# A change to a kernel

A Trainium2 kernel in raw Bass. Each change is traced through the code before it is run; then its result is given, and at the end why.

## The inputs

From the reference program:

~~~python
D_MODEL = 1024
BATCH = 1
SEQ = 512
DEPTH = 1
HEAD_DIM = 64
ATT_WIDTH = D_MODEL // 2
RWKV_WIDTH = D_MODEL - ATT_WIDTH
ATT_HEADS = ATT_WIDTH // HEAD_DIM
RWKV_HEADS = RWKV_WIDTH // HEAD_DIM
MIX_WIDTH = ATT_WIDTH + RWKV_WIDTH
DILATED_PATTERNS = ((128, 1), (512, 4), (2048, 16))
DECAY_LORA = 64
AAA_LORA = 64
GATE_LORA = 128
SHIFT_WIDTH = 3 * RWKV_WIDTH + DECAY_LORA + AAA_LORA + GATE_LORA
IN_WIDTH = 3 * ATT_WIDTH + SHIFT_WIDTH
PEER_N_KEYS = 128
PEER_N_EXPERTS = PEER_N_KEYS * PEER_N_KEYS
PEER_HEADS = 8
PEER_KEY_DIM = 256
PEER_TOPK = 16
PEER_TOKEN_BLOCK = 128
NORM_EPS = 1e-6
LNX_EPS = 64e-5
MASK_VALUE = -1e30
RET_W = 3 * D_MODEL // 8
RET_HEADS = RET_W // HEAD_DIM
HGRN_W = 3 * D_MODEL // 8
HGRN_HEADS = HGRN_W // HEAD_DIM
HGRN_DK = HEAD_DIM
GLA_W = D_MODEL // 4
GLA_HEADS = GLA_W // HEAD_DIM
GLA_DK = HEAD_DIM // 2
GLA_QK = GLA_HEADS * GLA_DK
GLA_GATE_RANK = 16
GLA_TAU = 16.0
D_MIX = RET_W + HGRN_W + GLA_W
CHUNK = 64
ROPE_BASE = 10000.0
def setup_inputs(seed=0):
    out = dict(first_inputs(seed))
    for name, value in second_inputs(seed + 1).items():
        if name != "x":
            out[name + "_2"] = value
    return out
def setup_inputs(seed=0):
    import zlib
    import numpy as np
    out = dict(_drawn_inputs(seed))
    spreads = {}
    factors = {'norm1_g': 4.017,
     'q_norm_g': 8.0,
     'k_norm_g': 8.0,
     'w_decay_up': 6.894,
     'k_k': 3.93,
     'k_a': 3.237,
     'lnx_g': 8.0,
     'lnx_b': 8.0,
     'norm2_g': 8.0,
     'peer_w_query': 3.061,
     'peer_sub_keys1': 3.006,
     'peer_sub_keys2': 3.229,
     'peer_u': 3.38,
     'peer_v': 3.004,
     'norm_mix_2': 5.812,
     'norm_ffn_2': 6.405,
     'ret_norm_2': 8.0,
     'hgrn_norm_2': 8.0,
     'gla_ba_2': 8.0,
     'gla_norm_2': 8.0,
     'router_group_b_2': 8.0,
     'router_expert_b_2': 34.868,
     'norm_final_2': 8.861}
    for name, (base, spread) in spreads.items():
        noise = np.random.default_rng([zlib.crc32(name.encode()), seed]).standard_normal(out[name].shape)
        drawn = base * np.exp(spread * noise) if base else spread * noise
        out[name] = jnp.asarray(drawn.astype(out[name].dtype))
    for name, factor in factors.items():
        out[name] = (out[name] * factor).astype(out[name].dtype)
    return out
~~~

## The kernel

This version passes the check below. Parts that the changes do not touch are left out, as marked.

~~~python
from contextlib import ExitStack
import math
import numpy as np
import concourse.bass as bass
from concourse import mybir
ALU = mybir.AluOpType
ACT = mybir.ActivationFunctionType
AX = mybir.AxisListType
F32 = mybir.dt.float32
F32R = mybir.dt.float32r
I32 = mybir.dt.int32
U32 = mybir.dt.uint32
P = 128
S = 512
TT = S // P
D = 1024
KD = D // P
HD = 64
# ... lines 19 to 25 left out
MOE_RING = 2
# ... lines 27 to 41 left out
RC = 64
# ... lines 43 to 93 left out
class Core:
    def __init__(self, nc, dram, ctx):
        self.nc, self.dram, self.ctx = nc, dram, ctx
        self.names = {}
        self.bank = [ctx.enter_context(nc.psum_tensor(f"bank{i}", [P, S], F32)) for i in range(8)]
    def sb(self, name, shape, dt=F32, ctx=None, side=None):
        n = self.names[name] = self.names.get(name, 0) + 1
        name = name if n == 1 else f"{name}_{n}"
        return (ctx or self.ctx).enter_context(self.nc.sbuf_tensor(name, shape, dt, side=side))
    def sems(self, ctx, *names):
        found = [ctx.enter_context(self.nc.semaphore(n)) for n in names]
        self.clear(found)
        return found if len(found) > 1 else found[0]
    def clear(self, sems):
        with self.nc.Block() as block:
            @block.sync
            def _(sp):
                for s in sems:
                    sp.sem_clear(s)
# ... lines 113 to 127 left out
RING = 3
class WeightRing:
    def __init__(self, core, items):
        self.core, self.items, self.issued = core, items, 0
        self.memory = ExitStack()
        self.slots = core.sb("weight_slots", [P, RING, KD * S], ctx=self.memory, side="right")
        self.loaded = [core.ctx.enter_context(core.nc.semaphore(f"weight_loaded{i}")) for i in range(RING)]
# ... lines 135 to 150 left out
            def _(sp):
                for i in range(max(0, self.issued - RING), self.issued):
                    self.arrived(sp, i)
# ... lines 154 to 160 left out
    core.x = core.sb("x", [P, KD, S])
    core.vec = core.sb("vec", [P, NVEC])
    core.ident = core.sb("ident", [P, P])
    core.ones = core.sb("ones", [P, P])
    core.headones = core.sb("headones", [P, P])
    core.cond = core.sb("cond", [P, 2 * KD])
    core.mod = core.sb("mod", [P, 12 * KD])
    core.gain = core.sb("gain", [P, 4 * KD])
    core.dispatched = nc.dram_tensor("dispatched", (MOE_TILES * MOE_T, D), F32, kind="Internal").ap()
    core.answered = nc.dram_tensor("answered", (MOE_TILES * MOE_T, D), F32, kind="Internal").ap()
# ... lines 171 to 176 left out
            def _(sp):
                sp.dma_start(core.vec[:, :], core.dram["vec"]).then_inc(in_loaded, 16)
                m.load(sp, m.SLOTS)
            @block.scalar
            def _(act):
                act.dma_start(core.ident[:, :], core.dram["ident"]).then_inc(in_loaded, 16)
                act.dma_start(core.ones[:, :], core.dram["ones"]).then_inc(in_loaded, 16)
                act.dma_start(core.headones[:, :], core.dram["headones"]).then_inc(in_loaded, 16)
                act.wait_ge(in_loaded, 64)
                act.activation(core.cond[:, :], core.vec[:, 0:2 * KD], ACT.Silu)
class Modulation:
    SLOTS, SUMS, BANK = 3, 3, 5
    ITEMS, NEEDED = 24, 4
    def __init__(self, core, st):
        self.core, self.issued = core, 0
        self.w = core.sb("mod_w", [P, self.SLOTS, KD, S], ctx=st)
        self.acc = core.sb("mod_acc", [P, self.SUMS, 2, S], ctx=st)
        self.weighed, self.acc_ready, self.summed, self.added = core.sems(st, "mod_weighed", "mod_acc_ready", "mod_summed", "mod_added")
        self.loaded = [core.ctx.enter_context(core.nc.semaphore(f"mod_loaded{i}")) for i in range(self.SLOTS)]
# ... lines 196 to 224 left out
    def finish(self, dve, lo, hi, norms):
        core = self.core
# ... lines 227 to 232 left out
        for j in norms:
            scale = 48 * (j // 2) + 24 * (j % 2) + 8
# ... lines 235 to 242 left out
        def _(sp):
            m.load(sp, m.NEEDED)
            sp.dma_start(core.x[:, :, :], core.dram["xT"].rearrange("(k p) t -> p k t", p=P)).then_inc(x_loaded, 16)
            core.ring.load(sp, 1)
            m.load(sp, m.NEEDED + m.SLOTS)
            core.ring.load(sp, RING)
            sp.wait_ge(x_loaded, 16)
        @block.tensor
        def _(pe):
            for n in range(m.NEEDED):
                m.on_tensor(pe, n)
        @block.vector
        def _(dve):
            for n in range(m.NEEDED):
                m.on_vector(dve, n)
            m.finish(dve, 0, m.NEEDED, [0])
def stage_norm(core, out, gain, shift):
    nc, x, total = core.nc, core.x, core.bank[0]
    with ExitStack() as st:
        rms = core.sb("rms", [P, S], ctx=st)
        squared, summed, rooted, scaled, shifted = core.sems(
# ... lines 264 to 266 left out
            def _(act):
                for k in range(KD):
                    act.activation(out[:, k, :], x[:, k, :], ACT.Square).then_inc(squared, 1)
                act.wait_ge(summed, 1)
                act.activation(rms[:, :], total[:, :], ACT.Sqrt, scale=1.0 / D, bias=1e-6).then_inc(rooted, 1)
                if shift is not None:
                    for k in range(KD):
                        act.wait_ge(scaled, k + 2)
                        act.activation(out[:, k, :], out[:, k, :], ACT.Identity, bias=shift[:, k:k + 1]).then_inc(shifted, 1)
            @block.tensor
            def _(pe):
                for k in range(KD):
                    pe.wait_ge(squared, k + 1)
                    mm = pe.matmul(total[:, :], core.ones[:, :], out[:, k, :], start=k == 0, stop=k == KD - 1)
                mm.then_inc(summed, 1)
            @block.vector
            def _(dve):
                dve.wait_ge(rooted, 1)
                dve.reciprocal(rms[:, :], rms[:, :]).then_inc(scaled, 1)
                dve.wait_ge(scaled, 1)
                for k in range(KD):
                    dve.scalar_tensor_tensor(out=out[:, k, :], in0=x[:, k, :], scalar=gain[:, k:k + 1], in1=rms[:, :],
                                             op0=ALU.mult, op1=ALU.mult).then_inc(scaled, 1)
# ... lines 290 to 298 left out
def stage_project_first(core, first, plan, rhs, m):
    nc, ring = core.nc, core.ring
    units = [(i, kind) + tile for i, (kind, tiles) in enumerate(tiles_of(core, first, plan)) for tile in tiles]
    NB, LAG = 5, 2
    with ExitStack() as st:
        bank_full, emptied = core.sems(st, "bank_full", "act_emptied")
        with nc.Block() as block:
            @block.sync
            def _(sp):
                ring.load(sp, first + len(plan) + RING)
# ... lines 309 to 330 left out
            def _(act):
                for u, (_, kind, f, rows, width, evac) in enumerate(units):
                    act.wait_ge(bank_full, u + 1)
                    evac(act, core.bank[u % NB][0:rows, 0:width], f).then_inc(emptied, 1)
                    m.load(act, m.NEEDED + u + 1 + m.SLOTS)
            @block.vector
            def _(dve):
                for u in range(len(units)):
                    m.on_vector(dve, m.NEEDED + u)
def stage_project(core, first, plan, rhs, only_dve=False):
# ... lines 341 to 366 left out
            def _(sp):
                ring.load(sp, first + len(plan) + RING)
# ... lines 369 to 381 left out
            def _(dve):
                def lower(i, k):
                    c, w = i * KD + k, ring.view(first + i)
                    dve.wait_ge(w_upper, c + 1)
                    dve.tensor_tensor(w_lo[:, c % CH, 0:w.shape[2]], w[:, k, :], w_hi[:, c % CH, 0:w.shape[2]].bitcast(F32),
                                      ALU.subtract).then_inc(w_split, 1)
                by_chunk(dve, lower, lambda f: not on_act(f), dve_emptied)
            @block.gpsimd
            def _(pool):
                for k in range(KD):
                    pool.wait_ge(r_upper, k + 1)
                    pool.tensor_tensor(r_lo[:, k, :], rhs[:, k, :], r_hi[:, k, :].bitcast(F32), ALU.subtract).then_inc(r_split, 1)
# ... lines 394 to 423 left out
def stage_attention(core, qk, v, att):
    nc = core.nc
    with ExitStack() as st:
# ... lines 427 to 442 left out
        sems = core.sems(st, *names)
# ... lines 444 to 447 left out
            def _(sp):
                sp.dma_start(dist[:, :, :], core.dram["dist"]).then_inc(tables, 16)
                sp.dma_start(count[:, :, :], core.dram["count"]).then_inc(tables, 16)
                sp.dma_start(slopes[:, :], core.dram["slopes"]).then_inc(tables, 16)
                rows = core.dispatched.rearrange("(n p) d -> p n d", p=P)
                for n in range(0, rows.shape[1], KD // 2):
                    m = min(KD // 2, rows.shape[1] - n)
                    sp.dma_start(rows[:, n:n + m, :], core.x[:, 0:2 * m, :].rearrange("p k t -> p (k t)").rearrange("p (n d) -> p n d", d=D)).then_inc(slots_filled, 16)
                sp.wait_ge(tables, 48)
        n_fills = -(-(core.dispatched.shape[0] // P) // (KD // 2))
        UNITS = [(h, i) for h in range(2) for i in range(TT)]
        with nc.Fori(0, 4) as pair:
            core.clear(sems)
            with nc.Block() as block:
                @block.gpsimd
                def _(pool):
                    pool.tensor_copy(kn[:, :], flat(qk[:, bass.ds(pair + 4, 1), :])).then_inc(k_staged, 1)
                    pool.tensor_copy(vs[:, :, :], v[:, :, bass.ds(pair * P, P)]).then_inc(v_staged, 1)
                @block.scalar
                def _(act):
# ... lines 468 to 472 left out
                    for h in range(2):
                        act.activation(qn[:, h, :], flat(qk[:, bass.ds(pair, 1), :]), ACT.Copy,
                                       scale=core.headones[:, HD * h:HD * h + 1]).then_inc(q_staged, 1)
# ... lines 476 to 553 left out
            def _(sp):
                sp.wait_ge(slots_filled, 16 * n_fills)
def inputs_to_dram(inputs):
    a = {k: np.asarray(v) for k, v in inputs.items()}
    cols = []
# ... lines 559 to 564 left out
    dram = {"vec": np.concatenate(cols, 1), "xT": a["x"][0].T, "positions": a["positions_2"]}
    for name, src in (("ada_w", "ada_w"), ("ada_w2", "w_ada_2"), ("w_in", "w_in"), ("w_in2", "w_in_2"), ("w_out", "w_out"),
                      ("w_out2", "w_out_2"), ("w_query", "peer_w_query"), ("g_up", "g_up"), ("wa2", "gla_wa2_2")):
        dram[name] = rows(src)
# ... lines 569 to 581 left out
def build(nc, dram, out):
    with ExitStack() as ctx:
        core = Core(nc, dram, ctx)
# ... lines 585 to 587 left out
        core.ring = WeightRing(core, cuts(dram["w_in"], IN1) + cuts(dram["w_out"], [512] * 2)
                               + cuts(dram["w_query"], [512] * 4) + cuts(dram["w_in2"], IN2)
                               + cuts(dram["w_out2"], [512] * 2))
        allocate(core)
        mixed = core.sb("mixed", [P, KD, S])
# ... lines 593 to 595 left out
def first_block(core, first, mixed):
    with ExitStack() as st:
        zr = core.sb("zr", [P, 14, S], ctx=st)
        with ExitStack() as s2:
# ... lines 600 to 602 left out
            with ExitStack() as s3:
# ... lines 604 to 607 left out
                stage_project_first(core, first, [("T", [copy_to(lambda f: qk[:, f, :])] * 4), ("T", [copy_to(lambda f: qk[:, 4 + f, :])] * 4),
                                                  ("N", copy_to(lambda t: v[:, t, :]))], h, m)
                stage_shifted(core, first + 3, h, zr, qk, m)
            stage_attention(core, qk, v, mixed)
        stage_rwkv(core, zr, mixed)
    stage_residual(core, first + 7, mixed, core.mod[:, 16:24])
    stage_peer(core, first + 9, mixed)
def stage_shifted(core, first, h, zr, qk, m):
    nc, ring = core.nc, core.ring
    N = 14
    with ExitStack() as st:
        stay = core.sb("stay", [P, N], ctx=st)
        gains = core.sb("qk_gains", [P, 2], ctx=st)
        sq = core.sb("qk_sq", [P, 2, S], ctx=st)
        stay_ready, gains_ready, bank_full, stayed, left, emptied = core.sems(
            st, "stay_ready", "gains_ready", "bank_full", "stayed", "left", "emptied")
        squared, summed, rooted, inverted, normed = core.sems(st, "squared", "summed", "rooted", "inverted", "normed")
        NQ = 8
        NB = 5
        item = lambda u: m.ITEMS - N + u
        done = m.NEEDED + 12
        with nc.Block() as block:
            @block.sync
            def _(sp):
                ring.load(sp, first + 4)
            @block.tensor
            def _(pe):
                for u in range(N):
                    ring.arrived(pe, first + u // 4)
                    if u >= NB:
                        pe.wait_ge(emptied, u - NB + 1)
                    w = ring.view(first + u // 4)
                    for k in range(KD):
                        mm = pe.matmul(core.bank[u % NB][:, :], w[:, k, (u % 4) * P:(u % 4) * P + P], h[:, k, :],
                                       start=k == 0, stop=k == KD - 1)
                    mm.then_inc(bank_full, 1)
                    if u % 4 == 3 or u == N - 1:
                        pe.wait_ge(bank_full, u + 1)
                        pe.sem_inc(ring.used, 1)
                    if u < NQ:
                        pe.wait_ge(squared, u + 1)
                        if u >= 2:
                            pe.wait_ge(rooted, u - 1)
                        pe.matmul(core.bank[6 + u % 2][:, :], core.headones[:, :], sq[:, u % 2, :], start=True, stop=True).then_inc(summed, 1)
# ... lines 652 to 655 left out
            def _(act):
                def square(j):
                    if j >= 2:
                        act.wait_ge(normed, j - 1)
                    act.activation(sq[:, j % 2, :], qk[:, j, :], ACT.Square).then_inc(squared, 1)
                def root(j):
                    act.wait_ge(summed, j + 1)
                    act.activation(sq[:, j % 2, :], core.bank[6 + j % 2][:, :], ACT.Sqrt, scale=1.0 / HD, bias=1e-6).then_inc(rooted, 1)
# ... lines 664 to 666 left out
                for u in range(N):
# ... lines 668 to 671 left out
                    act.wait_ge(bank_full, u + 1)
                    act.activation(zr[:, u, :], core.bank[u % NB][:, :], ACT.Copy, scale=stay[:, u:u + 1]).then_inc(stayed, 1)
# ... lines 674 to 676 left out
            def _(dve):
# ... lines 678 to 680 left out
                dve.tensor_scalar(gains[:, 0:1], core.col("q_norm_g"), HD ** -0.5, None, ALU.mult).then_inc(gains_ready, 1)
                dve.tensor_copy(gains[:, 1:2], core.col("k_norm_g")).then_inc(gains_ready, 1)
                dve.wait_ge(gains_ready, 2)
                def normalise(j):
                    dve.wait_ge(rooted, j + 1)
                    dve.reciprocal(sq[:, j % 2, :], sq[:, j % 2, :]).then_inc(inverted, 1)
                    dve.wait_ge(inverted, j + 1)
                    dve.scalar_tensor_tensor(out=qk[:, j, :], in0=qk[:, j, :], scalar=gains[:, j // 4:j // 4 + 1], in1=sq[:, j % 2, :],
                                             op0=ALU.mult, op1=ALU.mult).then_inc(normed, 1)
                for u in range(N):
                    if 1 <= u <= NQ:
                        normalise(u - 1)
                    ps = core.bank[u % NB]
                    dve.wait_ge(stayed, u + 1)
                    dve.scalar_tensor_tensor(out=zr[:, u, 1:S], in0=ps[:, 0:S - 1], scalar=core.col("mu_prev", u),
                                             in1=zr[:, u, 1:S], op0=ALU.mult, op1=ALU.add).then_inc(left, 1)
                    dve.wait_ge(left, u + 1)
                    dve.scalar_tensor_tensor(out=zr[:, u, 0:S - 1], in0=ps[:, 1:S], scalar=core.col("mu_next", u),
                                             in1=zr[:, u, 0:S - 1], op0=ALU.mult, op1=ALU.add).then_inc(emptied, 1)
# ... lines 700 to 702 left out
def stage_rwkv(core, zr, mixed):
    nc = core.nc
    R, K, V = 0, 4, 8
    with ExitStack() as st:
        sig = core.sb("decay_sig", [P, 8, S], ctx=st)
        a = core.sb("a", [P, 8, S], ctx=st)
        kk = core.sb("kk", [P, 4, S], ctx=st)
        sel = core.sb("rwkv_cols", [P, 4, 6], ctx=st)
        restart = core.sb("restart", [P, S], ctx=st)
        stage_rwkv_inputs(core, zr, sig, a, kk, sel, restart)
        stage_rwkv_scan(core, zr, sig, a, kk, sel, restart, mixed)
        stage_rwkv_output(core, zr, a, sel, mixed)
def stage_rwkv_inputs(core, zr, sig, a, kk, sel, restart):
    nc = core.nc
# ... lines 717 to 767 stand in the diff
                    dve.tensor_copy(sel[:, :, i], core.col(name, 0, 4))
                dve.tensor_scalar(sel[:, :, 1], core.col("k_a", 0, 4), -1.0, 1.0, ALU.mult, ALU.add)
# ... lines 770 to 780 stand in the diff
    ROUNDS, NC, NL = 8, S // RC, len(RLEVELS)
    lam = NEG_LOG_DECAY
    with ExitStack() as st:
        masks = core.sb("rwkv_masks", [P, 2 * (2 + NL), RC], ctx=st)
        picks = core.sb("rwkv_picks", [P, 6, RC], U32, ctx=st)
        eye = core.sb("rwkv_eye", [P, RC], ctx=st)
        total = core.sb("rwkv_total", [P, NC], ctx=st)
        step = core.sb("rwkv_step", [P, 2, NC], ctx=st)
        held = core.sb("rwkv_held", [P, 2, HD], ctx=st)
        work = core.sb("rwkv_work", [P, 21, S], ctx=st)
        lent = core.ring.slots[:, :, :].rearrange("p r (j t) -> p (r j) t", t=S)
        place = [work[:, i, :] for i in range(21)] + [lent[:, i, :] for i in range(8 * RING)]
        e1, e2, p_at, p_prev, p_inv, alpha, beta, kappa = place[0:8]
# ... lines 794 to 801 left out
        (tables, eyes, summed, raised, ops_dve, ops_pool, turned, turn_out, grams, gram_out, xs_full, xs_out, z_full, z_out, w_full, w_out,
         end_full, end_out, gain_out, u_full, u_out, s_full, state_out, held_out, y_full, y_copied, y_added) = core.sems(
# ... lines 804 to 810 left out
        half_rows = lambda j: slice(HD * j, HD * j + HD)
# ... lines 812 to 830 left out
        with nc.Block() as block:
            @block.sync
            def _(sp):
                sp.dma_start(masks[:, :, :], core.dram["rw_masks"]).then_inc(tables, 16)
                sp.dma_start(picks[:, :, :], core.dram["rw_picks"]).then_inc(tables, 16)
                sp.dma_start(eye[:, :], core.dram["rw_eye"]).then_inc(tables, 16)
                sp.wait_ge(tables, 48)
            @block.vector
            def _(dve):
                def prelude(n, part):
# ... lines 841 to 843 left out
                    if part == 0:
                        dve.tensor_tensor_scan(e1, restart[:, :], decay, 0.0, ALU.mult, ALU.add).then_inc(summed, 1)
# ... lines 846 to 853 left out
                    elif part == 2:
# ... lines 855 to 858 left out
                        dve.tensor_scalar(kappa, a[:, 4 * d + f, :], sel[:, f, 0:1], sel[:, f, 1:2], ALU.mult, ALU.add).then_inc(summed, 1)
                        dve.wait_ge(summed, at + 6)
                        dve.tensor_tensor(kappa, kappa, zr[:, K + f, :], ALU.mult).then_inc(summed, 1)
                    elif part == 3:
                        dve.wait_ge(raised, 4 * n + 1)
                        dve.scalar_tensor_tensor(out=alpha, in0=kk[:, f, :], scalar=-1.0, in1=p_prev, op0=ALU.mult, op1=ALU.mult).then_inc(ops_dve, 1)
# ... lines 865 to 891 left out
                def chain(n, hs):
# ... lines 893 to 908 left out
                    else:
                        dve.wait_ge(u_full, 7 * n + k)
                        dve.tensor_tensor(u_sb[:, mine], U_BANK[:, 0:HD], y0[:, mine], ALU.add).then_inc(u_out, 1)
# ... lines 912 to 961 left out
            def _(pool):
                def rates(n):
# ... lines 964 to 982 left out
            def _(act):
                def decays(n, part):
# ... lines 985 to 991 left out
                    else:
                        act.activation(p_inv, at, ACT.Exp, scale=-sign).then_inc(raised, 1)
                        act.wait_ge(summed, 7 * n + 5)
                        act.activation(step[:, n % 2, 0:NC - 1], step[:, n % 2, 0:NC - 1], ACT.Exp, scale=-0.5 * lam).then_inc(raised, 1)
                def copy_y(n):
                    if n >= 0 and not rev_of(n):
                        act.wait_ge(y_full, n + 1)
                        act.activation(mixed[:, 4 + pair_of(n), :], Y_BANK[:, :], ACT.Copy).then_inc(y_copied, 1)
# ... lines 1000 to 1027 left out
            def _(pe):
# ... lines 1029 to 1150 left out
                    chain(n - 1, 9)
                    for l in range(NL):
                        z_products(n, l)
                        if l < 2:
                            chain(n - 1, 10 + 2 * l)
                        else:
                            y_products(n - 1, range(3 * (l - 2), min(3 * (l - 2) + 3, NC)))
                        w_products(n, l)
                        if l < 2:
                            chain(n - 1, 11 + 2 * l)
                    end_products(n)
                for hs in range(14):
                    chain(ROUNDS - 1, hs)
# ... lines 1164 to 1242 stand in the diff
        def f(eng, psum, t):
            k = 4 * half + t
            return eng.scalar_tensor_tensor(out=x[:, k, :], in0=psum, scalar=gate[:, k:k + 1], in1=x[:, k, :],
                                            op0=ALU.mult, op1=ALU.add)
        return f
    stage_project(core, first, [("T", [evac(0)] * 4), ("T", [evac(1)] * 4)], src, only_dve=True)
def stage_peer(core, first, mixed):
    nc = core.nc
    h2 = mixed
    with ExitStack() as st:
        idx = core.sb("expert_idx", [P, TT, HK], U32, ctx=st)
        gates = core.sb("expert_gate", [P, TT, HK], ctx=st)
        q = core.sb("peer_q", [P, 2 * PEER_HEADS, S], ctx=st)
        stage_norm(core, h2, core.gain[:, 8:16], core.mod[:, 24:32])
        stage_project(core, first, [("T", [copy_to(lambda f, i=i: q[:, 4 * i + f, :])] * 4) for i in range(4)], h2)
# ... lines 1258 to 1260 left out
        stage_peer_experts(core, sc, idx, gates, hN, mixed, q)
def stage_peer_scores(core, q, h2, sc, hN):
    nc, bank = core.nc, core.bank
    with ExitStack() as st:
        keys = core.sb("peer_keys", [P, 2 * N_KEYS], ctx=st)
        keys_loaded, bank_full, act_emptied, dve_emptied = core.sems(st, "keys_loaded", "bank_full", "act_emptied", "dve_emptied")
        units = [("turn", i, g, 0) for i in range(TT) for g in range(2)]
        units += [("score", i, g, half) for i in range(TT) for half in range(2) for g in range(2)]
        def dest(unit):
# ... lines 1270 to 1274 left out
        with nc.Block() as block:
            @block.sync
            def _(sp):
                sp.dma_start(keys[:, :], core.dram["keys"]).then_inc(keys_loaded, 16)
                sp.wait_ge(keys_loaded, 16)
            @block.tensor
            def _(pe):
                for u, (kind, i, g, half) in enumerate(units):
# ... lines 1283 to 1286 left out
                    for j in range(4):
                        out = bank[u % 6][:, j * P:j * P + P]
                        if kind == "turn":
                            mm = pe.transpose(out, h2[:, 4 * g + j, i * P:i * P + P], core.ident[:, :])
# ... lines 1291 to 1293 left out
                    mm.then_inc(bank_full, 1)
            @block.scalar
            def _(act):
                for u in range(0, len(units), 2):
                    act.wait_ge(bank_full, u + 1)
                    act.activation(dest(units[u]), bank[u % 6][:, :], ACT.Copy).then_inc(act_emptied, 1)
            @block.vector
            def _(dve):
                for u in range(1, len(units), 2):
                    dve.wait_ge(bank_full, u + 1)
                    dve.tensor_copy(dest(units[u]), bank[u % 6][:, :]).then_inc(dve_emptied, 1)
class TopKeys:
    LOWEST = -3.0e38
    PARTS = 16
    def __init__(self, core, st, sc, idx, gates, scratch, iota):
        self.sc, self.idx, self.gates, self.iota = sc, idx, gates, iota
        self.step, self.gate, self.near_ready, self.near_raised, self.head_ready = core.sems(
            st, "topk_step", "topk_gate", "near_ready", "near_raised", "head_ready")
        self.steps = 0
        self.row = scratch[:, 0, 0:2 * N_KEYS].rearrange("p (a n) -> p a n", a=2)
# ... lines 1314 to 1323 left out
    def part_of_head(self, dve, g, part):
# ... lines 1325 to 1331 left out
        def gated():
            settled()
            dve.sem_inc(self.gate, 1)
        def first_max(values, v):
            gated()
            for r in range(len(v)):
                do(dve.max(v[r][:, 0:8], values[r]))
        def without(values, v, others):
            gated()
            for r in range(len(v)):
                do(dve.match_replace(others[r], v[r][:, 0:8], values[r], self.LOWEST))
        def first_places(values, v, where):
            gated()
            for r in range(len(v)):
                do(dve.max_index(where[r][:, 0:8], v[r][:, 0:8], values[r]))
        def second_max(others, v):
            gated()
# ... lines 1349 to 1416 left out
def stage_peer_experts(core, sc, idx, gates, hN, scratch, queries):
    nc, bank, x = core.nc, core.bank, core.x
    SLOTS, PAIR = 8, 2
# ... lines 1420 to 1423 left out
    with ExitStack() as st:
# ... lines 1425 to 1434 left out
        slot_free, pool_gate, dotted, gelued, weighed, diagonal, y_copied, y_turned, x_added, iota_loaded = core.sems(st, *names)
        arrived = [core.ctx.enter_context(nc.semaphore(f"rows_arrived{j}")) for j in range(SLOTS)]
        core.clear(arrived)
        with nc.Block() as block:
            @block.sync
            def _(sp):
                sp.dma_start(iota[:, :], core.dram["iota16"]).then_inc(iota_loaded, 16)
                sp.wait_ge(iota_loaded, 16)
# ... lines 1443 to 1481 left out
            def _(act):
# ... lines 1483 to 1490 left out
                for pair in range(N // PAIR):
# ... lines 1492 to 1500 left out
                    for i in range(PAIR):
                        if n >= SLOTS:
                            act.wait_ge(diagonal, n - SLOTS + i + 1)
                        act.activation(weight[:, j + i:j + i + 1], act_out[:, j + i:j + i + 1], ACT.Identity,
                                       scale=gates[:, t, column + i:column + i + 1]).then_inc(weighed, 1)
# ... lines 1506 to 1557 left out
def stage_mixer(core, zt, zg, v, mixed, lent):
    nc, bank = core.nc, core.bank
    NC, NL = S // RC, len(MIX_LEVELS)
# ... lines 1561 to 1567 left out
    with ExitStack() as st:
# ... lines 1569 to 1586 left out
        low, u, turns, restart = mixed[:, 0:3, :], mixed[:, 3:6, :], mixed[:, 6, :], mixed[:, 7, :]
        sq = [zg[:, 0, :], zg[:, 1, :], zg[:, 2, :], zg[:, 9, :], zg[:, 10, :], zg[:, 3, :], zg[:, 4, :], zg[:, 5, :]]
        ROWS = [3, 4, 5, 6, 7, 0, 1, 2]
# ... lines 1590 to 1620 left out
        with nc.Block() as block:
# ... lines 1622 to 1787 left out
            def _(dve):
# ... lines 1789 to 1817 left out
                def merge(g, j):
                    for n in pairs(g):
# ... lines 1820 to 1828 left out
                        else:
# ... lines 1830 to 1832 left out
                            which = columns(picks[:, j, :], m, 1).unsqueeze(1).to_broadcast([P, NC, RC // (2 * m), m])
# ... lines 1834 to 1848 left out
                def scale(j):
                    row = mixed[:, ROWS[j], :]
# ... lines 1851 to 1854 left out
                def gate(j):
                    row = mixed[:, ROWS[j], :]
                    dve.wait_ge(gates_raised, 3)
                    dve.wait_ge(scaled, j + 1)
                    dve.tensor_tensor(row, row, gates[j], ALU.mult).then_inc(gated, 1)
# ... lines 1860 to 2079 left out
def stage_route(core, h, hN, place, weight, expert_row, first_weights):
    nc, bank = core.nc, core.bank
    NR = N_GROUPS + N_EXPERTS
    with ExitStack() as st:
# ... lines 2084 to 2101 left out
        either = core.sb("expert_either", [P, TT, N_EXPERTS], ctx=st)
# ... lines 2103 to 2112 left out
        loaded, scored, h_turned, h_copied, step_sem, g_shifted, g_raised, e_shifted, e_raised, chosen_done, ranked = core.sems(
# ... lines 2114 to 2118 left out
            def _(sp):
                sp.dma_start(w[:, :, :], core.dram["router_w"].rearrange("(k p) n -> p k n", p=P)).then_inc(loaded, 16)
                sp.dma_start(b[:, :], core.dram["router_b"].rearrange("a n -> (a n)").partition_broadcast(P)).then_inc(loaded, 16)
                sp.dma_start(iota[:, :], core.dram["iota16"]).then_inc(loaded, 16)
                sp.dma_start(earlier[:, :], core.dram["earlier"]).then_inc(loaded, 16)
                sp.dma_start(table[:, :], core.dram["dispatch"]).then_inc(loaded, 16)
                sp.wait_ge(loaded, 80)
                first_weights(sp)
# ... lines 2127 to 2150 left out
            def _(act):
                act.wait_ge(g_shifted, 1)
                act.activation(ex[:, :, :], ex[:, :, :], ACT.Exp).then_inc(g_raised, 1)
                act.wait_ge(e_shifted, 1)
                act.activation(weight[:, :, 1], weight[:, :, 1], ACT.Exp).then_inc(e_raised, 1)
                for u in range(2 * TT):
                    i, half = divmod(u, 2)
                    act.wait_ge(h_turned, u + 1)
                    act.activation(hN[:, i, half * S:half * S + S], bank[2 + u % 4][:, :], ACT.Copy).then_inc(h_copied, 1)
# ... lines 2160 to 2245 left out
                def _(pool):
                    pool.tensor_copy(spot[:, :, :, 0], place[:, :, :]).then_inc(spotted, 1)
                    pool.wait_ge(spotted, 1)
                    for i in range(TT):
                        for j in range(2):
                            pool.indirect_dma_start(core.dispatched, bass.IndirectOffsetOnAxis(spot[:, i, j, :], 0),
                                                    hN[:, i, :], None).then_inc(dispatched, 16)
                    pool.wait_ge(dispatched, 2 * TT * 16)
        stage_experts(core, expert_row, weights, w_arrived)
        stage_combine(core, place, weight)
def stage_experts(core, expert_row, weights, w_arrived):
    nc, bank, T, N = core.nc, core.bank, MOE_T, MOE_TILES
# ... lines 2258 to 2264 left out
    with ExitStack() as st:
# ... lines 2266 to 2277 left out
        stored = [core.ctx.enter_context(nc.semaphore(f"tile_stored{s}")) for s in range(MOE_RING)]
# ... lines 2279 to 2457 left out
def stage_combine(core, place, weight):
    nc, bank, x = core.nc, core.bank, core.x
    gate = core.mod[:, 88:96]
    with ExitStack() as st:
        rows = core.sb("answers", [P, TT, 2, D], ctx=st)
        spot = core.sb("spot_then", [P, TT, 2, 1], U32, ctx=st)
        spotted, weighed, y_turned, x_added = core.sems(st, "spotted", "weighed", "y_turned", "x_added")
# ... lines 2465 to 2468 left out
            def _(pool):
                pool.tensor_copy(spot[:, :, :, 0], place[:, :, :]).then_inc(spotted, 1)
                pool.wait_ge(spotted, 1)
                for i in range(TT):
                    for j in range(2):
                        pool.indirect_dma_start(rows[:, i, j, :], None, core.answered,
                                                bass.IndirectOffsetOnAxis(spot[:, i, j, :], 0)).then_inc(arrived[i], 16)
# ... lines 2476 to 2490 left out
            def _(pe):
                for i in range(TT):
                    pe.wait_ge(weighed, 2 * i + 2)
                    for half in range(2):
                        if i >= 2:
                            pe.wait_ge(x_added, KD * (i - 2) + 4 * half + 4)
                        for k in range(4):
                            mm = pe.transpose(bank[(2 * i + half) % 4][:, k * P:k * P + P],
                                              rows[:, i, 0, (4 * half + k) * P:(4 * half + k + 1) * P], core.ident[:, :])
                        mm.then_inc(y_turned, 1)
def stage_output(core, buf, out):
    nc = core.nc
    stage_norm(core, buf, core.col("norm_final_2", 0, 8), None)
    stored = core.sems(core.ctx, "stored")
    with nc.Block() as block:
        @block.sync
        def _(sp):
            sp.dma_start(out.rearrange("(k p) t -> p k t", p=P), buf[:, :, :]).then_inc(stored, 16)
            sp.wait_ge(stored, 16)
# ... lines 2510 to 2514 left out
    dram = {k[3:]: nc.dram_tensor(k, a.shape, mybir.dt.from_np(a.dtype), kind="ExternalInput").ap() for k, a in arrays.items()}
# ... lines 2516 to 2519 left out
~~~

## The check

Each version is built for the chip and then run in the instruction-level simulator with its race detector on. The run must end, and the outputs must be finite and agree with the reference within bounds. A version can fail by a data race, a semaphore race, a deadlock, NaN or inf, wrong values, a read of memory that it has not written, or a refusal by the build. The simulator fills memory that was never written with NaN and refuses most reads of bytes that still belong to an earlier tile. The race detector takes semaphore waits and drains, with what follows from them, as order. Queue order serves between TensorE's matmuls and transposes, except in the row-tile case below; on another engine it does not order a compute instruction's write after an earlier compute instruction's read, whatever the distance. It also counts as data races, when nothing orders them, two engines on one PSUM bank and 32-partition quadrant, reads included; two matmuls from different row tiles of one tiling mode into one bank and quadrant; and two Pool instructions in which different Q7 cores both read or both write the same 16 partitions, the cores being counted from each operand's start partition. A wait on an engine's compute instruction covers its earlier compute instructions. Most reads of SBUF or PSUM bytes last written under another tensor's name are refused, padding included.

## Change 1, to the kernel above

~~~diff
--- before.py
+++ after.py
@@ -717,51 +717,56 @@
     with ExitStack() as st:
         lora = core.sb("lora", [P, 2, 2 * S], ctx=st)
         low = core.sb("low", [P, S], ctx=st)
-        sq = core.sb("kk_sq", [P, 2, S], ctx=st)
-        lora_zeroed = core.sems(st, "lora_zeroed")
-        loaded, squashed, bank_full, emptied, made, squared, kk_full, clamped, rooted, inverted = core.sems(
-            st, "lora_loaded", "squashed", "bank_full", "emptied", "kk_made", "squared", "kk_full", "clamped", "rooted", "inverted")
+        sq = core.sb("kk_sq", [P, 4, S], ctx=st)
+        lora_zeroed, loaded, restart_loaded, squashed, bank_full, emptied, made, squared, kk_full, clamped, logged, inverted = core.sems(
+            st, "lora_zeroed", "lora_loaded", "restart_loaded", "squashed", "bank_full", "emptied", "kk_made", "squared", "kk_full", "clamped", "logged",
+            "inverted")
         UNITS = [(d, f, which) for d in range(2) for f in range(4) for which in range(2)]
+        NB = 4
         with nc.Block() as block:
             @block.sync
             def _(sp):
                 sp.dma_start(lora[0:HD, 0, :], core.dram["decay_up"]).then_inc(loaded, 16)
                 sp.dma_start(lora[HD:P, 1, :], core.dram["a_up"]).then_inc(loaded, 16)
-                sp.dma_start(restart[:, :], core.dram["rw_restart"]).then_inc(loaded, 16)
-                sp.wait_ge(loaded, 48)
+                sp.dma_start(restart[:, :], core.dram["rw_restart"]).then_inc(restart_loaded, 16)
+                sp.wait_ge(loaded, 32)
+                sp.wait_ge(restart_loaded, 16)
+            @block.gpsimd
+            def _(pool):
+                pool.memset(lora[HD:P, 0, :], 0.0).then_inc(lora_zeroed, 1)
+                pool.memset(lora[0:HD, 1, :], 0.0).then_inc(lora_zeroed, 1)
             @block.scalar
             def _(act):
                 act.activation(low[0:HD, :], zr[0:HD, 12, :], ACT.Tanh).then_inc(squashed, 1)
                 act.activation(low[HD:P, :], zr[HD:P, 12, :], ACT.Copy).then_inc(squashed, 1)
+                for f in range(4):
+                    act.wait_ge(made, f + 1)
+                    act.activation(sq[:, f, :], kk[:, f, :], ACT.Square).then_inc(squared, 1)
                 for u, (d, f, which) in enumerate(UNITS):
                     act.wait_ge(bank_full, u + 1)
                     dest, bias = (sig, "w_decay0") if which == 0 else (a, "a_gate0")
-                    act.activation(dest[:, 4 * d + f, :], core.bank[u % 6][:, :], ACT.Sigmoid,
+                    act.activation(dest[:, 4 * d + f, :], core.bank[u % NB][:, :], ACT.Sigmoid,
                                    bias=core.col(bias, 4 * d + f)).then_inc(emptied, 1)
+                act.wait_ge(clamped, 4)
+                act.activation(sq[:, :, :], sq[:, :, :], ACT.Ln).then_inc(logged, 1)
+                act.wait_ge(logged, 1)
                 for f in range(4):
-                    act.wait_ge(made, f + 1)
-                    if f >= 2:
-                        act.wait_ge(inverted, 2 * f - 2)
-                    act.activation(sq[:, f % 2, :], kk[:, f, :], ACT.Square).then_inc(squared, 1)
-                    act.wait_ge(clamped, f + 1)
-                    act.activation(sq[:, f % 2, :], sq[:, f % 2, :], ACT.Sqrt).then_inc(rooted, 1)
+                    act.activation(sq[:, f, :], sq[:, f, :], ACT.Exp, scale=-0.5).then_inc(inverted, 1)
             @block.tensor
             def _(pe):
-                pe.wait_ge(loaded, 48)
+                for f in range(4):
+                    pe.wait_ge(squared, f + 1)
+                    pe.matmul(core.bank[NB + f][:, :], core.headones[:, :], sq[:, f, :], start=True, stop=True).then_inc(kk_full, 1)
+                pe.wait_ge(loaded, 32)
                 pe.wait_ge(squashed, 2)
                 pe.wait_ge(lora_zeroed, 2)
                 for u, (d, f, which) in enumerate(UNITS):
-                    if u >= 6:
-                        pe.wait_ge(emptied, u - 5)
-                    pe.matmul(core.bank[u % 6][:, :], lora[:, which, d * S + f * P:d * S + f * P + P], low[:, :],
+                    if u >= NB:
+                        pe.wait_ge(emptied, u - NB + 1)
+                    pe.matmul(core.bank[u % NB][:, :], lora[:, which, d * S + f * P:d * S + f * P + P], low[:, :],
                               start=True, stop=True).then_inc(bank_full, 1)
-                for f in range(4):
-                    pe.wait_ge(squared, f + 1)
-                    pe.matmul(core.bank[6 + f % 2][:, :], core.headones[:, :], sq[:, f % 2, :], start=True, stop=True).then_inc(kk_full, 1)
             @block.vector
             def _(dve):
-                dve.memset(lora[HD:P, 0, :], 0.0).then_inc(lora_zeroed, 1)
-                dve.memset(lora[0:HD, 1, :], 0.0).then_inc(lora_zeroed, 1)
                 for f in range(4):
                     dve.tensor_scalar(kk[:, f, :], zr[:, 4 + f, :], core.col("k_k", f), None, ALU.mult).then_inc(made, 1)
                 for i, name in ((0, "k_a"), (3, "r_k"), (4, "lnx_g"), (5, "lnx_b")):
@@ -770,11 +775,10 @@
                 dve.tensor_scalar(sel[:, :, 2], core.col("k_a", 0, 4), 0.5, None, ALU.mult)
                 for f in range(4):
                     dve.wait_ge(kk_full, f + 1)
-                    dve.tensor_scalar(sq[:, f % 2, :], core.bank[6 + f % 2][:, :], 1e-12, None, ALU.max).then_inc(clamped, 1)
-                    dve.wait_ge(rooted, f + 1)
-                    dve.reciprocal(sq[:, f % 2, :], sq[:, f % 2, :]).then_inc(inverted, 1)
-                    dve.wait_ge(inverted, 2 * f + 1)
-                    dve.tensor_tensor(kk[:, f, :], kk[:, f, :], sq[:, f % 2, :], ALU.mult).then_inc(inverted, 1)
+                    dve.tensor_scalar(sq[:, f, :], core.bank[NB + f][:, :], 1e-12, None, ALU.max).then_inc(clamped, 1)
+                for f in range(4):
+                    dve.wait_ge(inverted, f + 1)
+                    dve.tensor_tensor(kk[:, f, :], kk[:, f, :], sq[:, f, :], ALU.mult)
 def stage_rwkv_scan(core, zr, sig, a, kk, sel, restart, mixed):
     nc, bank = core.nc, core.bank
     R, K, V = 0, 4, 8
@@ -1164,79 +1168,117 @@
                 y_products(ROUNDS - 1, range(NC))
 def stage_rwkv_output(core, zr, a, sel, mixed):
     nc, bank = core.nc, core.bank
+    FULL = 4
+    PAIRS_ON_DVE = (0,)
     with ExitStack() as st:
         gate_in = core.sb("gate_in", [P, S], ctx=st)
         g_up = core.sb("g_up", [P, S], ctx=st)
-        g_w = core.sb("g_w", [P, P], ctx=st)
-        yc = core.sb("yc", [P, S], ctx=st)
-        sq = core.sb("y_sq", [P, S], ctx=st)
-        bonus = core.sb("bonus", [P, S], ctx=st)
-        cols = core.sb("out_cols", [P, 6], ctx=st)
-        sems = core.sems(st, "g_loaded", "cols_staged", "gate_staged", "y_summed", "centred", "squared", "sq_summed", "rooted",
-                         "inverted", "normed", "rates", "weighed", "b_summed", "bonused", "added", "gated", "stored")
-        (g_loaded, cols_staged, gate_staged, y_summed, centred, squared, sq_summed, rooted, inverted, normed, rates, weighed,
-         b_summed, bonused, added, gated, stored) = sems
+        centre = core.sb("centre", [P, P], ctx=st)
+        sq = core.sb("y_sq", [P, FULL, S], ctx=st)
+        bonus = core.sb("bonus", [P, FULL, S], ctx=st)
+        cols = core.sb("out_cols", [P, FULL, 2], ctx=st)
+        (g_loaded, gate_squashed, centre_made, cols_made, y_centred, squared, sq_summed, logged, inverted, rated, scaled, keyed, weighed,
+         b_summed, bonused, normed, added, g_full, stored) = core.sems(
+            st, "g_loaded", "gate_squashed", "centre_made", "cols_made", "y_centred", "squared", "sq_summed", "logged", "inverted", "rated", "scaled",
+            "keyed", "weighed", "b_summed", "bonused", "normed", "added", "g_full", "stored")
+        sum_bank = lambda f: bank[4 + f % 2]
+        bonus_bank = lambda f: bank[6 + f % 2]
+        gate_bank = lambda f: bank[4 + f % 2]
         with nc.Block() as block:
             @block.sync
             def _(sp):
                 sp.dma_start(g_up[:, :], core.dram["g_up"]).then_inc(g_loaded, 16)
                 core.ring.load(sp, core.ring.issued + RING)
                 sp.wait_ge(g_loaded, 16)
+            @block.gpsimd
+            def _(pool):
+                for f in range(FULL):
+                    pool.tensor_tensor(bonus[:, f, :], a[:, f, :], a[:, f + 4, :], ALU.add).then_inc(rated, 1)
+                    if f not in PAIRS_ON_DVE:
+                        pool.wait_ge(scaled, f + 1)
+                        pool.tensor_tensor(bonus[:, f, :], bonus[:, f, :], zr[:, 4 + f, :], ALU.mult).then_inc(keyed, 1)
+                        pool.wait_ge(keyed, f + 1)
+                        pool.tensor_tensor(bonus[:, f, :], bonus[:, f, :], zr[:, f, :], ALU.mult).then_inc(weighed, 1)
             @block.scalar
             def _(act):
-                act.activation(gate_in[:, :], zr[:, 13, :], ACT.Sigmoid)
-        with nc.Fori(0, 4) as f:
-            core.clear(sems)
-            row = lambda t, first: t[:, bass.ds(f + first, 1), :].rearrange("p a t -> p (a t)")
-            with nc.Block() as block:
-                @block.tensor
-                def _(pe):
-                    pe.matmul(bank[0][:, :], core.headones[:, :], row(mixed, 4), start=True, stop=True).then_inc(y_summed, 1)
-                    pe.wait_ge(gate_staged, 1)
-                    pe.matmul(bank[3][:, :], g_w[:, :], gate_in[:, :], start=True, stop=True).then_inc(gated, 1)
-                    pe.wait_ge(squared, 1)
-                    pe.matmul(bank[1][:, :], core.headones[:, :], sq[:, :], start=True, stop=True).then_inc(sq_summed, 1)
-                    pe.wait_ge(weighed, 4)
-                    pe.matmul(bank[2][:, :], core.headones[:, :], bonus[:, :], start=True, stop=True).then_inc(b_summed, 1)
-                @block.gpsimd
-                def _(pool):
-                    pool.tensor_tensor(bonus[:, :], row(a, 0), row(a, 4), ALU.add).then_inc(rates, 1)
-                    pool.tensor_copy(g_w[:, :], g_up[:, bass.ds(f * P, P)]).then_inc(gate_staged, 1)
-                @block.scalar
-                def _(act):
-                    act.wait_ge(centred, 1)
-                    act.activation(sq[:, :], yc[:, :], ACT.Square).then_inc(squared, 1)
-                    act.wait_ge(sq_summed, 1)
-                    act.activation(sq[:, :], bank[1][:, :], ACT.Sqrt, scale=1.0 / HD, bias=64e-5).then_inc(rooted, 1)
-                @block.vector
-                def _(dve):
-                    dve.tensor_copy(cols[:, :], row(sel, 0)).then_inc(cols_staged, 1)
-                    dve.wait_ge(y_summed, 1)
-                    dve.scalar_tensor_tensor(out=yc[:, :], in0=bank[0][:, :], scalar=-1.0 / HD, in1=row(mixed, 4),
-                                             op0=ALU.mult, op1=ALU.add).then_inc(centred, 1)
-                    dve.wait_ge(cols_staged, 1)
-                    dve.wait_ge(rates, 1)
-                    dve.tensor_scalar(bonus[:, :], bonus[:, :], cols[:, 2:3], cols[:, 1:2], ALU.mult, ALU.add).then_inc(weighed, 1)
-                    dve.wait_ge(weighed, 1)
-                    dve.tensor_tensor(bonus[:, :], bonus[:, :], row(zr, 4), ALU.mult).then_inc(weighed, 1)
-                    dve.wait_ge(weighed, 2)
-                    dve.scalar_tensor_tensor(out=bonus[:, :], in0=bonus[:, :], scalar=cols[:, 3:4], in1=row(zr, 0),
-                                             op0=ALU.mult, op1=ALU.mult).then_inc(weighed, 1)
-                    dve.wait_ge(rooted, 1)
-                    dve.wait_ge(weighed, 3)
-                    dve.reciprocal(sq[:, :], sq[:, :]).then_inc(weighed, 1)
-                    dve.wait_ge(weighed, 4)
-                    dve.scalar_tensor_tensor(out=yc[:, :], in0=yc[:, :], scalar=cols[:, 4:5], in1=sq[:, :],
+                act.activation(gate_in[:, :], zr[:, 13, :], ACT.Sigmoid).then_inc(gate_squashed, 1)
+                act.wait_ge(cols_made, 2)
+                def rate(f):
+                    act.wait_ge(rated, f + 1)
+                    act.activation(bonus[:, f, :], bonus[:, f, :], ACT.Identity, scale=cols[:, f, 0:1], bias=cols[:, f, 1:2]).then_inc(scaled, 1)
+                for f in range(FULL):
+                    if f < 2:
+                        rate(f)
+                    act.wait_ge(y_centred, f + 1)
+                    act.activation(sq[:, f, :], bank[f][:, :], ACT.Square).then_inc(squared, 1)
+                for f in range(FULL):
+                    act.wait_ge(sq_summed, f + 1)
+                    act.activation(sq[:, f, :], sum_bank(f)[:, :], ACT.Ln, scale=1.0 / HD, bias=64e-5).then_inc(logged, 1)
+                    if f < 2:
+                        rate(f + 2)
+                for f in range(FULL):
+                    act.wait_ge(logged, f + 1)
+                    act.activation(sq[:, f, :], sq[:, f, :], ACT.Exp, scale=-0.5).then_inc(inverted, 1)
+            @block.tensor
+            def _(pe):
+                def bonus_sum(f):
+                    pe.wait_ge(weighed, f + 1)
+                    if f >= 2:
+                        pe.wait_ge(bonused, f - 1)
+                    pe.matmul(bonus_bank(f)[:, :], core.headones[:, :], bonus[:, f, :], start=True, stop=True).then_inc(b_summed, 1)
+                def gate(f):
+                    if f < 2:
+                        pe.wait_ge(logged, f + 3)
+                    else:
+                        pe.wait_ge(stored, f - 1)
+                    pe.matmul(gate_bank(f)[:, :], g_up[:, f * P:f * P + P], gate_in[:, :], start=True, stop=True).then_inc(g_full, 1)
+                pe.wait_ge(centre_made, 1)
+                for f in range(FULL):
+                    pe.matmul(bank[f][:, :], centre[:, :], mixed[:, 4 + f, :], start=True, stop=True).then_inc(y_centred, 1)
+                for f in range(FULL):
+                    pe.wait_ge(squared, f + 1)
+                    if f >= 2:
+                        pe.wait_ge(logged, f - 1)
+                    pe.matmul(sum_bank(f)[:, :], core.headones[:, :], sq[:, f, :], start=True, stop=True).then_inc(sq_summed, 1)
+                bonus_sum(0)
+                bonus_sum(1)
+                pe.wait_ge(gate_squashed, 1)
+                pe.wait_ge(g_loaded, 16)
+                gate(0)
+                gate(1)
+                bonus_sum(2)
+                gate(2)
+                bonus_sum(3)
+                gate(3)
+            @block.vector
+            def _(dve):
+                dve.scalar_tensor_tensor(out=centre[:, :], in0=core.headones[:, :], scalar=-1.0 / HD, in1=core.ident[:, :],
+                                         op0=ALU.mult, op1=ALU.add).then_inc(centre_made, 1)
+                dve.tensor_tensor(cols[:, :, 0], sel[:, :, 2], sel[:, :, 3], ALU.mult).then_inc(cols_made, 1)
+                dve.tensor_tensor(cols[:, :, 1], sel[:, :, 1], sel[:, :, 3], ALU.mult).then_inc(cols_made, 1)
+                for f in PAIRS_ON_DVE:
+                    dve.wait_ge(scaled, f + 1)
+                    dve.tensor_tensor(bonus[:, f, :], bonus[:, f, :], zr[:, 4 + f, :], ALU.mult).then_inc(keyed, 1)
+                    dve.wait_ge(keyed, f + 1)
+                    dve.tensor_tensor(bonus[:, f, :], bonus[:, f, :], zr[:, f, :], ALU.mult).then_inc(weighed, 1)
+                def bonus_of(f):
+                    dve.wait_ge(b_summed, f + 1)
+                    dve.tensor_tensor(bonus[:, f, :], bonus_bank(f)[:, :], zr[:, 8 + f, :], ALU.mult).then_inc(bonused, 1)
+                bonus_of(0)
+                bonus_of(1)
+                for f in range(FULL):
+                    dve.wait_ge(inverted, f + 1)
+                    dve.scalar_tensor_tensor(out=sq[:, f, :], in0=bank[f][:, :], scalar=sel[:, f, 4:5], in1=sq[:, f, :],
                                              op0=ALU.mult, op1=ALU.mult).then_inc(normed, 1)
-                    dve.wait_ge(b_summed, 1)
-                    dve.tensor_tensor(bonus[:, :], bank[2][:, :], row(zr, 8), ALU.mult).then_inc(bonused, 1)
-                    dve.wait_ge(normed, 1)
-                    dve.wait_ge(bonused, 1)
-                    dve.scalar_tensor_tensor(out=yc[:, :], in0=yc[:, :], scalar=cols[:, 5:6], in1=bonus[:, :],
+                    if f + 2 < FULL:
+                        bonus_of(f + 2)
+                    dve.wait_ge(normed, f + 1)
+                    dve.wait_ge(bonused, f + 1)
+                    dve.scalar_tensor_tensor(out=sq[:, f, :], in0=sq[:, f, :], scalar=sel[:, f, 5:6], in1=bonus[:, f, :],
                                              op0=ALU.add, op1=ALU.add).then_inc(added, 1)
-                    dve.wait_ge(added, 1)
-                    dve.wait_ge(gated, 1)
-                    dve.tensor_tensor(row(mixed, 4), bank[3][:, :], yc[:, :], ALU.mult).then_inc(stored, 1)
+                    dve.wait_ge(added, f + 1)
+                    dve.wait_ge(g_full, f + 1)
+                    dve.tensor_tensor(mixed[:, 4 + f, :], gate_bank(f)[:, :], sq[:, f, :], ALU.mult).then_inc(stored, 1)
 def stage_residual(core, first, src, gate):
     x = core.x
     def evac(half):
~~~

### Trace

1. Diff in order.
 - Inputs header: `sq` grows to [P,4,S]; twelve semaphores, `restart_loaded` and `logged` new, `rooted` gone; `NB = 4`.
 - Inputs sync/gpsimd: restart DMA gets its own semaphore; the two `lora` memsets move from Vector to Pool.
 - Inputs scalar/tensor: Square moves first; unit banks become 0-3, kk banks 4-7; Sqrt plus reciprocal becomes Ln then Exp(-0.5).
 - Inputs vector: clamps first, then four products on `inverted`.
 - Output: the `Fori` becomes one unrolled block; `centre`, `sq`, `bonus`, `cols`; banks 0-3 hold centred y, 4/5 the sums then gates, 6/7 the bonus; Pool, ACT and DVE share `keyed`/`weighed`/`scaled`/`rated` work; `PAIRS_ON_DVE = (0,)`.

2. Do the semaphore lists unpack? Inputs: twelve targets, twelve strings. Output: 13 targets up to `weighed`, then six more, 19; strings are 11 plus 8, 19. Both match.

3. Space: inputs now hold `lora` 8 KiB, `low` 2 KiB, `sq` 8 KiB, 18 KiB. Output holds 4 KiB of gate tensors, 0.5 KiB `centre`, 16 KiB of `sq` and `bonus`, and 32 bytes of `cols`. In the same place the scan allocates `work` of 21 × 2 KiB = 42 KiB. Neither stage becomes the peak.

4. Pool memsets: `lora[HD:P, 0, :]` and `lora[0:HD, 1, :]` touch partitions 64-127 and 0-63. Counting cores from each start partition, cores 0-3 serve both, but on disjoint partitions, so neither 16-partition group is written twice. The DMAs write the other halves. PE closes both with `pe.wait_ge(loaded, 32)` and `pe.wait_ge(lora_zeroed, 2)`. 32 is the full total of two DMAs, so no partial count is used. `restart` is waited by SP inside the block.

5. Inputs, kk path. f=0: DVE writes `kk[0]`, `made`=1; ACT squares into `sq[0]`, `squared`=1; PE multiplies into bank 4, `kk_full`=1; DVE clamps bank 4 into `sq[0]`, whose PE read is covered by `kk_full`. f=3 uses bank 7 and `sq[3]`. ACT waits `clamped` 4, takes Ln over 4 × 512 elements, `logged`=1, waits it, then Exp in place. DVE waits `inverted` f+1 and multiplies `kk[f]`; its own earlier write is ordered through `made`, `squared`, `kk_full`. Least input to Ln is 1e-12, giving exp(13.8) ≈ 1e6, finite. exp(-0.5 ln v) equals the old 1/sqrt(v).

6. Inputs, units: u=0..3 fill banks 0-3; u=4 waits `emptied` 1 before bank 0; u=15 waits 12 before bank 3. Bank 4-7 readers do not share a bank with these. ACT's order is Squares, Sigmoids, then `clamped` 4; PE's kk matmuls precede the units, and DVE's clamps depend only on `kk_full`. No cycle.

7. Output algebra: `centre` = ident − headones/64, symmetric, so bank f holds y minus its head mean. `cols[...,0]` = sel2·sel3 and `cols[...,1]` = sel1·sel3, so Identity gives (rate·sel2 + sel1)·sel3, then times K and R rows: the old product with r_k folded in. Ln(v/64 + 64e-5) and Exp(-0.5) give the old inverse root. Values agree if order holds.

8. Output, deadlock? ACT does rate(0), Square 0, rate(1), Squares 1-3, then Ln 0, rate(2), Ln 1, rate(3), Ln 2, Ln 3. rate(2) needs `rated` 3, so Pool must finish f=1, which needs `scaled` 2 (already issued) and `keyed` 2, one of which is DVE's after `scaled` 1. PE sum f=2 waits `logged` 1. gate(0) waits `logged` 3, so bank 4's last Ln is done; gate(1) waits 4. DVE trip 0 runs bonus_of(2) on `b_summed` 3, which PE issues before gate(2)'s wait on `stored` 1; trip 1's bonus_of(3) needs `b_summed` 4, issued after gate(2), whose `stored` 1 is trip 0's. gate(3) waits `stored` 2. It closes without a cycle.

9. Output, banks: ACT Square reads bank f after `y_centred`; DVE reads it after `inverted` f+1, later on ACT. Banks 6/7 are reused after `bonused` f−1. Banks 4/5 are reused by gates after `stored` f−1. Ordered throughout.

10. Who increments `keyed`? DVE for f=0: `dve.wait_ge(scaled, f + 1)`, a product `.then_inc(keyed, 1)`, then `dve.wait_ge(keyed, f + 1)`, that is, 1. Pool for f=1,2,3: after `pool.wait_ge(scaled, f + 1)` it increments the same `keyed` and waits 2, 3, 4. Can Pool's f=1 increment arrive before DVE's f=0? Pool needs only `rated` from itself and `scaled` 2 from ACT; ACT reaches `scaled` 2 after rate(0), `y_centred` 1, Square 0 and rate(1). `y_centred` needs `centre_made`, which DVE issues before its f=0 product, so nothing there follows that product. Hence Pool's increment and DVE's are unordered, and DVE's wait for 1 can be met by either.

11. Consequence: if Pool's arrives first, DVE's second product reads `bonus[:, 0, :]` while its own first may not have landed. The Trainium skill's VectorE page says the pipeline drain does not make a same-engine read after write safe, so that wait was needed. Pool's own wait for 2 is sound: before it passes, only DVE's one and Pool's one exist.

12. `weighed` has the same shape. DVE's final f=0 product increments it, and Pool's f=1 product does too. Pool's f=1 passes `keyed` 2, which orders it after DVE's first product but not after its second. PE's `bonus_sum(0)` runs `pe.wait_ge(weighed, f + 1)`, i.e. 1, and then reads `bonus[:, 0, :]`. Pool's f=1 increment can satisfy it. A count of 2 for `bonus_sum(1)` needs DVE plus Pool f=1, or Pool f=1 and f=2: Pool's f=2 needs `scaled` 3 from rate(2), which follows Ln 0 on ACT and does not wait for DVE's `weighed`. So that wait is ambiguous too.

13. Does timing or another line close it? On a likely schedule DVE starts at `scaled` 1, ahead of Pool, so values may come out right. No line orders Pool's first `keyed` after DVE's, and the detector takes waits and drains, with what follows from them, as order.

14. Weighing: the inputs stage, algebra, banks and progress close. The fault is two engines incrementing `keyed` and `weighed` with partial-count waits, met first at DVE's `wait_ge(keyed, 1)`. It is a wait that different increments can meet; the unprotected `bonus[:, 0, :]` read is its consequence. The forecast is a semaphore race.

Verdict before the run: it fails with a semaphore race (chance of passing: 7 in 100).

### Result

The version failed with a semaphore race.

~~~text
SemaphoreRace: Pool (I-7926) increments semaphore 198:keyed from 1 to 2 and is not ordered after DVE (I-8020)'s wait for it >= 1, which can be met by DVE (I-8018) (incremented it to 1) and also by this update: on hardware the wait may pass after either.
~~~

## Trying a fix

Step 10 found this: I-8018 is DVE's first f=0 product, I-8020 follows its wait for `keyed` 1, and I-7926 is Pool's f=1 increment. Step 12's `weighed` is the twin. Making Pool wait for `weighed` f before its products orders both semaphores without adding any.

~~~diff
--- before.py
+++ after.py
@@ -1196,4 +1196,5 @@
                     pool.tensor_tensor(bonus[:, f, :], a[:, f, :], a[:, f + 4, :], ALU.add).then_inc(rated, 1)
                     if f not in PAIRS_ON_DVE:
+                        pool.wait_ge(weighed, f)
                         pool.wait_ge(scaled, f + 1)
                         pool.tensor_tensor(bonus[:, f, :], bonus[:, f, :], zr[:, 4 + f, :], ALU.mult).then_inc(keyed, 1)
~~~

At f=1 only DVE can supply `weighed` 1, after its `keyed` wait, so Pool's increments follow that wait and DVE's counted increment. Later waits count Pool's own products, in order. DVE's f=0 work needs only `rated` 1, `scaled` 1 and its own `keyed`, none behind the new wait, so no cycle appears. Pool's f=1 now stands behind DVE's f=0. A second fault hidden by the first remains the main risk. Chance of passing: 88 in 100.

The patched version passed the check.

The pass bears out that waiting for `weighed` f orders both semaphores; the patched version was not run on a chip. It cures the fault with more order than needed: Pool's f=1 products now follow both of DVE's f=0 products, so that overlap is given up. The forecast's "needs only `rated` 1, `scaled` 1 and its own `keyed`" leaves out `cols_made` 2, which ACT awaits before `rate(0)` and DVE itself supplies; no cycle follows.

## Why change 1 failed

An increment that a wait did not count is safe when it is ordered after the wait, or after the increments that the wait counted; here Pool's was ordered after neither. A chip would be exposed too, by step 11's stale read, though no run on a chip is shown. In the original kernel only DVE incremented `weighed`, so its waits were unambiguous.

The trace in hindsight. Step 10 decided it, and the result settles it as a semaphore race there. Step 13's guess that DVE would come first agrees with the message's "from 1 to 2". Step 12's second fault, on `weighed`, is not in the message, which names `keyed` alone; by the code it is real, though for `bonus_sum(1)` either set that reaches 2 contains Pool's f=1 product, so there the count is ambiguous but the data it reads is finished. Step 9 is loose on banks 4/5: `gate(0)` and `gate(1)` wait on `logged` 3 and 4, as step 8 has it, and only the later two gates wait on `stored`. The pass of the patched version supports steps 4 to 9, with that correction, for the simulator only.

To carry over. When work on a counted semaphore is split between engines, list every incrementer of it and check for each wait that no set of increments other than the intended one can reach the count; otherwise order each increment that the wait does not count after the wait, or after the increments that it counts, or give each engine its own semaphore.
